# A change to a kernel

A Trainium2 kernel in raw Bass. Each change is traced through the code before it is run; then its result is given, and at the end why.

## The inputs

From the reference program:

~~~python
D_MODEL = 1024
BATCH = 1
SEQ = 256
DEPTH = 2
N_MIXERS = 2
PLE_DIM = 256
FFN_HIDDEN = ((8 * D_MODEL // 3 + 255) // 256) * 256
DA_HEADS = 8
DA_HEAD_DIM = D_MODEL // (2 * DA_HEADS)
Q_BLOCK = 128
NA_HEADS = 16
NA_HEAD_DIM = D_MODEL // NA_HEADS
GRID_W = 64
NA_KR = 8
NA_KC = 16
NORM_EPS = 1e-6
SUBLN_EPS = 1e-5
N_EVEN = (DEPTH + 1) // 2
N_ODD = DEPTH // 2
HEAD_DIM = 64
CONV_W = 3
A_W = D_MODEL // 2
B_W = D_MODEL - A_W
POOL_WINDOWS = (2, 4, 8, 16)
N_POOL = len(POOL_WINDOWS)
POOL_G = B_W // N_POOL
EV_IN_W = 3 * A_W + B_W
MIX_W = A_W + B_W
H_FOX = D_MODEL // (2 * HEAD_DIM)
H_MOBA = D_MODEL // (2 * HEAD_DIM)
H_ATT = H_FOX + H_MOBA
ATT_W = H_ATT * HEAD_DIM
OD_IN_W = 3 * ATT_W + H_FOX
ATTN_SCALE = HEAD_DIM ** -0.5
FOX_Q_BLOCK = 128
MOBA_BLOCK = 256
MOBA_TOPK = 3
MOBA_Q_CHUNK = 32
T5_BUCKETS = 32
T5_MAX_DIST = 128
FORGET_BIAS_INIT = 2.0
D_FF = 2816
RMS_EPS = 1e-6
_drawn_inputs = setup_inputs
def setup_inputs(seed=0):
    out = dict(first_inputs(seed))
    for name, value in second_inputs(seed + 1).items():
        if name != "x":
            out[name + "_2"] = value
    return out
def setup_inputs(seed=0):
    import zlib
    import numpy as np
    out = dict(_drawn_inputs(seed))
    spreads = {}
    factors = {'norm_ple': 5.121,
     'da_lambda_k1': 8.0,
     'da_lambda_q2': 8.0,
     'na_b_qkv': 3.552,
     'ffn_conv_b_2': 7.629}
    for name, (base, spread) in spreads.items():
        noise = np.random.default_rng([zlib.crc32(name.encode()), seed]).standard_normal(out[name].shape)
        drawn = base * np.exp(spread * noise) if base else spread * noise
        out[name] = jnp.asarray(drawn.astype(out[name].dtype))
    for name, factor in factors.items():
        out[name] = (out[name] * factor).astype(out[name].dtype)
    return out
~~~

## The kernel

This version passes the check below. Parts that the changes do not touch are left out, as marked.

~~~python
from contextlib import ExitStack
import numpy as np
import concourse.bass as bass
from concourse import mybir
F32 = mybir.dt.float32
F32R = mybir.dt.float32r
ALU = mybir.AluOpType
ACT = mybir.ActivationFunctionType
X = mybir.AxisListType.X
P = 128
D = 1024
S = 256
KT = D // P
# ... lines 14 to 26 left out
CHUNK = KT * 256
# ... lines 28 to 32 left out
COL_SUBLN = 32 + 8 * FT
# ... lines 34 to 37 left out
F_W = 64
# ... lines 39 to 66 left out
NORMS = ("mix0", "ffn0", "ple0", "mix1", "ffn1", "ple1", "mix2", "ffn2", "mix3", "ffn3")
NORM = {name: n for n, name in enumerate(NORMS)}
# ... lines 69 to 71 left out
XBUF = {"mix0": 0, "ffn0": 1, "ple0": 1, "mix1": 0, "ffn1": 1, "ple1": 1, "mix2": 0, "ffn2": 0,
# ... lines 73 to 83 left out
ATTENTIONS = (("qk0", "wo0", "v0"), ("qk1", "wo1", "v1"), ("qk3", "wo3", "v3"))
# ... lines 85 to 102 left out
def mixer_kernel(nc, w, cols, consts, evconst, out):
    with ExitStack() as ctx:
# ... lines 105 to 108 left out
        raw = sb("raw", [P, RING, CHUNK])
        whi = sb("whi", [P, RING, CHUNK], F32R)
        wlo = sb("wlo", [P, RING, CHUNK], F32R)
        h = sb("h", [P, KT, S])
        with ExitStack() as c:
            xs = [sb(f"x{i}", [P, KT, 2, S], F32R, c) for i in range(2)]
# ... lines 115 to 169 left out
        x0_in = [sem(f"x0_in{p}") for p in range(4)]
        w0_in = [sem(f"w0_in{a}") for a in range(4)]
        w1_in = [sem(f"w1_in{a}") for a in range(2)]
        first_x = sem("first_x")
        piece_hi = sem("piece_hi")
        xg_ok = sem("xg_ok")
        first_hi = sem("first_hi")
        first_lo = sem("first_lo")
        w_in = [sem(f"w_in{i}") for i in range(RING)]
        w_hi = sem("w_hi")
# ... lines 180 to 199 left out
        x_hi = sem("x_hi")
        x_lo = sem("x_lo")
# ... lines 202 to 267 left out
        def gamma(name, k):
            if name == "mix2":
                return gmid[:, k:k + 1]
            return gcol[:, GAM[name] + k:GAM[name] + k + 1]
# ... lines 272 to 289 left out
        def other(name):
            return xs[1 - XBUF[name]]
        def scaled_pair(p):
            return probT[:, p % 2, :].rearrange("p (k t) -> p k t", k=2)
        def p_parts(layer):
            b = other(f"ple{layer}")
            return spare[1 - XBUF[f"ple{layer}"]][:, 2, :, :], b[:, 0:2, 0, :], b[:, 0:2, 1, :]
# ... lines 297 to 316 left out
        def x_source(p):
            return w["x"][2 * p * P:(2 * p + 2) * P, :].rearrange("(k p) t -> p k t", p=P)
        def first_piece(t, q):
            if q < 4:
                return t[:, 0, 512 * q:512 * (q + 1)]
            return t[:, 1, D * (q - 4):D * (q - 3)]
        def chunk_slots(name, i):
            c = START[name] + i
            if KIND[name] in "TG":
                return [slot2(raw, c)[:, a:a + 1, :] for a in range(2)]
            s8 = slot8(raw, c, F_W if name == "f3" else 256)
# ... lines 328 to 357 left out
        block = ctx.enter_context(nc.Block())
        @block.sync
        def _(sp):
            def load_x(p):
                sp.dma_start(h[:, 2 * p:2 * p + 2, :], x_source(p)).then_inc(x0_in[p], 16)
            def load_chunk(name, i):
                src, dst = chunk_sources(name, i), chunk_slots(name, i)
                c = START[name] + i
# ... lines 366 to 374 stand in the diff
                sp.dma_start(dst[a], src[a]).then_inc(w1_in[a], 16)
            load_x(2)
            load_x(3)
            load_chunk("v0", 2)
            def ffn_chunk(name):
                c0 = START[name]
                def load(turn, jj):
                    j = RING * turn + jj
                    sp.wait_ge(w_lo, c0 - RING + 1 + j)
                    for a in range(2):
                        src = w[name][a][:, bass.ds(P * j, P)].rearrange("(k p) n -> p k n", p=P)
                        sp.dma_start(slot8(raw, c0 + jj)[:, :, P * a:P * (a + 1)], src
                                     ).then_inc(w_in[(c0 + jj) % RING], 16)
                return load
            for name, kind, n in PLAN:
                if name[:3] == "ffn":
                    ffn_chunks(sp, ffn_chunk(name))
                    continue
                for i in range(n):
                    c = START[name] + i
                    if c >= RING:
                        sp.wait_ge(w_lo, c - RING + 1)
                        load_chunk(name, i)
                    if c == RING:
                        sp.dma_start(cst[:], consts[:, 0:NCONST]).then_inc(const_in, 16)
                        sp.dma_start(col[:], cols).then_inc(const_in, 16)
                        sp.dma_start(lamv[:], w["lam"].partition_broadcast(P)).then_inc(lam_in, 16)
                    if c == RING + 1:
                        sp.dma_start(dist[:], consts[:, NCONST:C_NEAR]).then_inc(dist_in, 16)
            for q in (0, 1, 3, 2):
                if q == 2:
                    sp.wait_ge(out_ac, 1)
                else:
                    sp.wait_ge(out_ok, (1, 2, 0, 3)[q])
                t, n = q // 2, q % 2
                sp.dma_start(out[t * P:(t + 1) * P, n * 512:(n + 1) * 512], y_part(q)
                             ).then_inc(store, 16)
            sp.wait_ge(store, 16 * 4)
        @block.gpsimd
        def _(gp):
# ... lines 415 to 422 left out
            nc.gpsimd.tensor_tensor(gmid[:], fin, gcol[:, GAM["mix2"]:GAM["mix2"] + KT], ALU.mult)
            nc.gpsimd.tensor_scalar(gsc[:], fin, D ** -0.5, None, ALU.mult).then_inc(gmid_ok, 1)
            def rstd(name):
                n = NORM[name]
# ... lines 427 to 436 left out
            rstd("mix0")
            gp.wait_ge(const_in, 32)
            link(nc.gpsimd.tensor_scalar(col[:, COL_BQK:COL_BQK + 8], col[:, COL_BQK:COL_BQK + 8],
                                         0.125, None, ALU.mult))
            nc.gpsimd.tensor_scalar(pcol(COL_SUBLN), pcol(COL_SUBLN), 1.0 - LAM_INIT, None,
                                    ALU.mult).then_inc(cst_ok, 1)
            def load_neighbourhood(h0):
                gp.dma_start(nab[:, h0:h0 + 2, :], w["rpb"][:, h0:h0 + 2, :]).then_inc(nab_in, 16)
            for layer in range(2):
                if layer == 0:
                    for j in range(PAIRS):
                        gp.wait_ge(o_sq, j + 1)
                        link(nc.gpsimd.tensor_scalar(ostat[:, 1, j, :], ostat[:, 0, j, :],
                                                     1.0 / P, SUBLN_EPS, ALU.mult, ALU.add))
# ... lines 451 to 491 left out
            for head in range(8):
                for t in range(TT):
                    off, n = span(2, t)
                    ins = nc.gpsimd.tensor_tensor(fbias[:, head, off:off + n],
                                                  causal[:, off:off + n], fkey[:, head, 0:n],
                                                  ALU.subtract)
# ... lines 498 to 506 left out
        def _(ac):
# ... lines 508 to 512 left out
            def split(c, turn=0):
# ... lines 514 to 519 left out
                nc.scalar.copy(whi[:, c % RING, 0:n], raw[:, c % RING, 0:n]).then_inc(w_hi, 1)
            def split_first(q):
                ac.wait_ge(w0_in[q] if q < 4 else w1_in[q - 4], 16)
                nc.scalar.copy(first_piece(whi, q), first_piece(raw, q)
                               ).then_inc(w_hi if q in (3, 5) else first_hi, 1)
            def split_third():
                ac.wait_ge(w_in[2], 32)
                for kk in range(2):
                    nc.scalar.copy(slot2(whi, 2)[:, kk, :], slot2(raw, 2)[:, kk, :]
                                   ).then_inc(w_hi if kk else first_hi, 1)
# ... lines 530 to 532 left out
            def split_p(layer):
                praw, phi, _ = p_parts(layer)
                ac.wait_ge(p_in, 16 * (layer + 1))
                nc.scalar.copy(phi, praw).then_inc(p_hi, 1)
            def h_ready(name, p):
# ... lines 538 to 540 left out
                else:
                    ac.wait_ge(x0_in[p], 16)
            def take_x(name, p):
                h_ready(name, p)
                if name == "mix1":
# ... lines 546 to 549 left out
                    nc.scalar.copy(xs[XBUF[name]][:, 2 * p:2 * p + 2, 0, :],
                                   xg[:, 2 * p:2 * p + 2, :]).then_inc(x_hi, 2)
                    return
                for k in range(2 * p, 2 * p + 2):
                    nc.scalar.activation(xs[XBUF[name]][:, k, 0, :], h[:, k, :], ACT.Copy,
                                         scale=gamma(name, k)).then_inc(x_hi, 1)
# ... lines 556 to 569 left out
            def scaled_by_gamma(k0):
                for k in range(k0, k0 + 4):
                    ins = nc.scalar.activation(xg[:, k, :], h[:, k, :], ACT.Copy,
                                               scale=gamma("mix0", k))
# ... lines 574 to 579 left out
            def copy_out(name, i):
                c, at = START[name] + i, qk_tile(name, i)
                ac.wait_ge(w_used, c + 1)
                scale = 0.125 if i % 2 == 0 else 1.0
# ... lines 584 to 589 left out
                if name == "qk3":
                    nc.scalar.activation(qkT[:, at:at + 2, :], ps[:, b0:b0 + 2, S:2 * S], ACT.Copy,
                                         scale=scale).then_inc(qk_half, 1)
# ... lines 593 to 595 left out
                for f in range(2):
                    ins = nc.scalar.activation(qkT[:, at + f, :], bank(b0 + f)[:, S:2 * S],
                                               ACT.Identity, bias=pcol(COL_BQK + at + f),
                                               scale=scale)
                ins.then_inc(qk_half, 1)
            def attention(a):
                base, units = SC_BASE[a], UNITS
                qk, wo, _ = ATTENTIONS[a]
                ob = xs[O_BUF]
# ... lines 605 to 626 left out
                def take_o(j):
                    if a == 0:
# ... lines 629 to 631 left out
                        nc.scalar.activation(ob[:, j, 0, :], bank(7)[:, S:2 * S], ACT.Copy,
                                             scale=pcol(COL_SUBLN)).then_inc(mix_hi, 1)
# ... lines 634 to 663 left out
            def ffn(layer):
# ... lines 665 to 669 left out
                def hi(turn, jj):
# ... lines 671 to 682 left out
                def chunk(turn, jj):
# ... lines 684 to 686 left out
                    if conv:
# ... lines 688 to 697 left out
                        nc.scalar.activation(acc[:, jj, :], gu[:, jj, 0, :], ACT.Identity,
                                             bias=col[:, bass.ds(COL_CONVB[layer - 2] + j, 1)],
                                             scale=tap).then_inc(conv_a, 1)
                        if one:
                            silu(*one)
                        if two:
                            hi(*two)
# ... lines 705 to 712 left out
                    if one:
                        hi(*one)
                ffn_chunks(ac, chunk)
                if conv:
                    silu(FT // RING, 0)
                    hi(FT // RING - 1, RING - 1)
                hi(FT // RING, 0)
# ... lines 720 to 724 left out
            def final():
                for q in range(4):
                    if q < 3:
                        ac.wait_ge(part_out, FOURTH["down3"] + q + 1)
                    else:
                        ac.wait_ge(w_used, last("down3") + 1)
                    nc.scalar.activation(fsq(q), bank(q), ACT.Square, scale=D ** -0.5,
                                         accum_out=fsum[:, q:q + 1]).then_inc(fsq_ok, 1)
                ac.wait_ge(frstd_ok, 2)
                ac.wait_ge(fhg_ok, 3)
# ... lines 735 to 752 stand in the diff
            split_first(4)
            split_first(5)
            take_x("mix0", 2)
            take_x("mix0", 3)
            for p in range(2):
                squares("mix0", p)
            split_third()
            for p in range(2, 4):
                squares("mix0", p)
# ... lines 762 to 800 left out
            def pool_hi(g0):
                ac.wait_ge(pool_out, g0 + 2)
                for g in range(g0, g0 + 2):
                    ins = nc.scalar.activation(eb[:, 4 + g, 0, :], bank(EVOUT_BANKS[g])[:, 0:S],
                                               ACT.Copy, scale=pcol(COL_PSCALE + g))
# ... lines 806 to 829 left out
            link(nc.scalar.activation(osb_f(prob)[0], osb_f(prob)[0], ACT.Exp, scale=-1.0))
# ... lines 831 to 841 left out
        def _(ve):
# ... lines 843 to 847 left out
            def split(c, turn=0):
                if c >= NCHUNKS:
                    return
                ve.wait_ge(w_hi, c + 1 + RING * turn)
                n = width(c)
                nc.vector.tensor_tensor(wlo[:, c % RING, 0:n], raw[:, c % RING, 0:n],
                                        whi[:, c % RING, 0:n].bitcast(F32), ALU.subtract
                                        ).then_inc(w_lo, 1)
            def half_split(c, part):
                ve.wait_ge(w_hi, c + 1)
                n = width(c) // 2
                cs = slice(part * n, (part + 1) * n)
                ins = nc.vector.tensor_tensor(wlo[:, c % RING, cs], raw[:, c % RING, cs],
                                              whi[:, c % RING, cs].bitcast(F32), ALU.subtract)
# ... lines 862 to 873 stand in the diff
            def split_third():
                for kk in range(2):
# ... lines 876 to 882 stand in the diff
            def splits(name, skip=0):
                for i in range(COUNT[name] - skip):
                    split(START[name] + i + RING)
            def split_p(layer):
                praw, phi, plo = p_parts(layer)
# ... lines 888 to 893 stand in the diff
                    pair = slice(2 * p, 2 * p + 2)
                    ve.wait_ge(x_hi, 8 * n + 2 * p + 2)
                    nc.vector.tensor_tensor(x[:, pair, 1, :], xg[:, pair, :],
                                            x[:, pair, 0, :].bitcast(F32), ALU.subtract
# ... lines 898 to 908 stand in the diff
                if n == MID:
                    link(nc.vector.tensor_scalar(tiny[:, 8:10], ss[:, 0:2], NORM_EPS, None,
                                                 ALU.add))
                    nc.vector.scalar_tensor_tensor(
                        out=tiny[:, 10:12], in0=tiny[:, 8:10], scalar=NORM_EPS, in1=ss[:, 2:4],
                        op0=ALU.mult, op1=ALU.add).then_inc(mean_ok, 1)
                    return
                nc.vector.tensor_scalar(tiny[:, 8:10], ss[:, 0:2], NORM_EPS, None, ALU.add
                                        ).then_inc(mean_ok, 1)
            def rows_of_r(name):
                n = NORM[name]
# ... lines 920 to 925 left out
            def take_r(name):
                ve.wait_ge(r_out, NORM[name] + 1)
# ... lines 928 to 932 left out
            def add_square(name, p):
                total = ssum[:, 0, :]
                ve.wait_ge(sq_ok, 4 * NORM[name] + p + 1)
# ... lines 936 to 960 left out
            def take_v(a):
                name = ATTENTIONS[a][2]
                for t in range(TT):
                    for n in range(2):
# ... lines 965 to 970 left out
                        if a == 1:
                            ve.wait_ge(vbias_in, 16)
                            ins = nc.vector.scalar_tensor_tensor(
                                out=to, in0=src, scalar=tiny[:, 6 + t:7 + t],
                                in1=vbias[:, n * 512:(n + 1) * 512], op0=ALU.mult, op1=ALU.add)
                        else:
                            ins = nc.vector.tensor_scalar(to, src, tiny[:, 6 + t:7 + t], None,
                                                          ALU.mult)
                        ins.then_inc(v_ok, 1)
            def updates(wname, banks, name):
# ... lines 981 to 983 left out
                for p in range(4):
                    if p < 3:
                        update(wname, banks, name, p + 1)
                    lo_x(name, p)
# ... lines 988 to 995 left out
            def copy_out(i):
# ... lines 997 to 1003 left out
                nc.vector.tensor_tensor(dst, src, over2(rst[:]), ALU.mult).then_inc(copied, 1)
            def scaled(a, p):
                name = ("mix0", "mix1", "mix3")[a]
# ... lines 1007 to 1010 left out
                if a < 2:
                    nc.vector.tensor_tensor(scaled_pair(p), xg[:, 2 * p:2 * p + 2, :],
                                            over2(rst[:]), ALU.mult).then_inc(xn_ok, 1)
                    return
                for f in range(2):
                    k = 2 * p + f
                    ins = nc.vector.scalar_tensor_tensor(
                        out=scaled_pair(p)[:, f, :], in0=h[:, k, :], scalar=gamma(name, k),
                        in1=rst[:], op0=ALU.mult, op1=ALU.mult)
                ins.then_inc(xn_ok, 1)
            def scaled_lo(a, p):
                x = xs[N_BUF][:, 2 * p:2 * p + 2, :, :]
                ve.wait_ge(xn_hi, 4 * a + p + 1)
                nc.vector.tensor_tensor(x[:, :, 1, :], scaled_pair(p), x[:, :, 0, :].bitcast(F32),
                                        ALU.subtract).then_inc(xn_lo, 1)
            def lambdas():
                ve.wait_ge(lam_in, 16)
                for i in range(2):
                    ins = nc.vector.tensor_tensor_reduce(
                        out=onrm[:, 0, i * DH:(i + 1) * DH], in0=lamv[:, 2 * i, :],
                        in1=lamv[:, 2 * i + 1, :], scale=1.0, scalar=0.0, op0=ALU.mult,
                        op1=ALU.add, accum_out=tiny[:, i:i + 1])
                    ins.then_inc(lam_sum, 1)
            def values(a):
                name, mix = ATTENTIONS[a][2], ("mix0", "mix1", "mix3")[a]
# ... lines 1036 to 1062 left out
            def attention(a):
                base, units = SC_BASE[a], UNITS
                qk, wo, _ = ATTENTIONS[a]
# ... lines 1066 to 1150 left out
                def lo_out(j):
                    ve.wait_ge(mix_hi, MIX_BASE[wo] + j + 1)
                    if a == 0:
                        ins = nc.vector.scalar_tensor_tensor(
                            out=ob[:, j, 1, :], in0=bank(7)[:, S:2 * S], scalar=pcol(COL_SUBLN),
                            in1=ob[:, j, 0, :].bitcast(F32), op0=ALU.mult, op1=ALU.subtract)
                    else:
                        at = pair_at(a, j)
                        ins = nc.vector.tensor_tensor(ob[:, at, 1, :], bank(7)[:, 0:S],
                                                      ob[:, at, 0, :].bitcast(F32), ALU.subtract)
# ... lines 1161 to 1164 left out
                if a == 0:
                    ve.wait_ge(lam_exp, 1)
                    link(nc.vector.tensor_tensor(tiny[:, 5:6], tiny[:, 3:4], tiny[:, 2:3],
                                                 ALU.subtract))
                    link(nc.vector.tensor_scalar(tiny[:, 4:5], tiny[:, 5:6], -LAM_INIT, None,
                                                 ALU.add))
                def add_halves(i):
# ... lines 1172 to 1174 left out
                    nc.vector.scalar_tensor_tensor(
                        out=dst, in0=ps[:, b0:b0 + 2, 0:S], scalar=0.125 if i % 2 == 0 else 1.0,
                        in1=dst, op0=ALU.mult, op1=ALU.add).then_inc(copied, 1)
                for s in range(STEPS):
# ... lines 1179 to 1197 left out
                    elif 3 <= s < STEPS - 1:
# ... lines 1199 to 1204 left out
            def ffn(layer):
# ... lines 1206 to 1210 left out
                def lo(turn, jj):
                    j = RING * turn + jj
                    ve.wait_ge(hid_hi, base + 1 + j)
                    nc.vector.tensor_tensor(hid[:, bass.ds(j, 1), 1, :], value(jj),
                                            hid[:, bass.ds(j, 1), 0, :].bitcast(F32), ALU.subtract
                                            ).then_inc(hid_lo, 1)
                def mul(turn, jj):
# ... lines 1218 to 1220 left out
                    nc.vector.tensor_tensor(at, at, gu[:, jj, 1, :], ALU.mult).then_inc(mul_ok, 1)
                def taps(turn, jj):
# ... lines 1223 to 1227 left out
                    nc.vector.scalar_tensor_tensor(
                        out=a[:, 1:S], in0=gu[:, jj, 0, 0:S - 1], scalar=tap(1),
                        in1=a[:, 1:S], op0=ALU.mult, op1=ALU.add).then_inc(conv_b, 1)
                    ve.wait_ge(conv_b, n)
                    nc.vector.scalar_tensor_tensor(
                        out=a[:, 2:S], in0=gu[:, jj, 0, 0:S - 2], scalar=tap(0),
                        in1=a[:, 2:S], op0=ALU.mult, op1=ALU.add).then_inc(conv_ok, 1)
                def chunk(turn, jj):
# ... lines 1236 to 1240 left out
                    if conv:
# ... lines 1242 to 1245 left out
                        nc.vector.tensor_tensor(g, g, over2(rst[:]), ALU.mult).then_inc(gu_ok, 1)
# ... lines 1247 to 1252 left out
                        if two:
                            lo(*two)
# ... lines 1255 to 1257 left out
                    if two:
                        lo(*two)
# ... lines 1260 to 1263 left out
                    nc.vector.tensor_tensor(g, g, over2(rst[:]), ALU.mult).then_inc(gu_ok, 1)
# ... lines 1265 to 1270 left out
                lo(FT // RING - 1, RING - 1)
                lo(FT // RING, 0)
            def down(layer, name):
                for i in range(12):
                    if i % 3 == 2:
# ... lines 1276 to 1278 left out
                        hp = h[:, 2 * p:2 * p + 2, :]
                        link(nc.vector.tensor_tensor(hp, ps[:, b0:b0 + 2, 0:S], hp, ALU.add))
                        nc.vector.tensor_tensor(hp, ps[:, b0:b0 + 2, S:2 * S], hp, ALU.add
                                                ).then_inc(h_ok, 1)
                        lo_x(name, p)
                        if p:
                            add_square(name, p)
                        if p == 3:
# ... lines 1287 to 1300 stand in the diff
            lo_x("mix0", 2)
            lo_x("mix0", 3)
            add_square("mix0", 1)
            split_third()
            add_square("mix0", 2)
            add_square("mix0", 3)
            fold_squares("mix0")
            for layer in range(2):
# ... lines 1309 to 1320 left out
                for i in range(4):
                    ve.wait_ge(w_used, START[gate] + i + 1)
                    src = bank(GATE_BANKS[i]).rearrange("p (f t) -> p f t", f=2)
                    nc.vector.tensor_tensor(gu[:, i % RING, :, :], src, over2(rst[:]), ALU.mult
# ... lines 1325 to 1327 left out
                    if i and layer == 0:
                        lo_x(target, i - 1)
# ... lines 1330 to 1332 left out
                    link(nc.vector.tensor_tensor(gu_gate(i), bank(PROJ_BANKS[i]), gu_gate(i),
                                                 ALU.mult))
                    nc.vector.tensor_tensor(hpair(i), gu_gate(i), hpair(i), ALU.add
                                            ).then_inc(h_ok, 1)
                    if layer:
                        lo_x(target, i)
                split(last(gate) + RING)
                if layer == 0:
                    lo_x(target, 3)
# ... lines 1342 to 1353 left out
            def pooling():
# ... lines 1355 to 1363 left out
                for g in range(2):
                    window = pool[:, 1 + g, g:4:2, 16:16 + S]
                    link(nc.vector.tensor_tensor(window, window, icnt[:, g:4:2, :], ALU.mult))
                    nc.vector.tensor_tensor(window, window, pool[:, 0, g:4:2, 16:16 + S],
                                            ALU.subtract).then_inc(pool_ok, 1)
# ... lines 1369 to 1379 left out
            def pool_lo(g0):
                ve.wait_ge(mix_hi, MIX_BASE["evout"] + 1 + g0 // 2)
                for g in range(g0, g0 + 2):
                    ins = nc.vector.scalar_tensor_tensor(
                        out=eb[:, 4 + g, 1, :], in0=bank(EVOUT_BANKS[g])[:, 0:S],
                        scalar=pcol(COL_PSCALE + g), in1=eb[:, 4 + g, 0, :].bitcast(F32),
                        op0=ALU.mult, op1=ALU.subtract)
                ins.then_inc(mix_lo, 1)
            def final_first(k0):
                for k in range(k0, k0 + 4):
                    ins = nc.vector.scalar_tensor_tensor(
                        out=h[:, k, :], in0=h[:, k, :], scalar=gamma("fin1", k), in1=r1,
                        op0=ALU.mult, op1=ALU.mult)
# ... lines 1393 to 1404 left out
            link(nc.vector.tensor_tensor(cval[:], z[:, 4:8, :], z[:, 8:12, :], ALU.mult))
            for tap in range(3):
                for i in range(4):
                    wc = pcol(COL_EVCONV + 3 * i + 2 - tap)
                    if tap == 0:
                        ins = nc.vector.tensor_scalar(ya[:, i, :], cval[:, i, :], wc, None,
                                                      ALU.mult)
                    else:
                        ins = nc.vector.scalar_tensor_tensor(
                            out=ya[:, i, tap:S], in0=cval[:, i, 0:S - tap], scalar=wc,
                            in1=ya[:, i, tap:S], op0=ALU.mult, op1=ALU.add)
# ... lines 1416 to 1421 left out
            nc.vector.tensor_tensor(ya[:], ya[:], z[:, 0:4, :], ALU.mult).then_inc(ya_ok, 1)
            ve.wait_ge(mix_hi, MIX_BASE["evout"] + 3)
            nc.vector.tensor_tensor(eb[:, 0:4, 1, :], ya[:], eb[:, 0:4, 0, :].bitcast(F32),
                                    ALU.subtract).then_inc(mix_lo, 1)
# ... lines 1426 to 1453 left out
            def final_gamma(q):
                ve.wait_ge(fsq_ok, q + 1)
                n = q % 2
                nc.vector.tensor_tensor(hg_part(q), bank(q), gfin[:, n * 512:(n + 1) * 512],
                                        ALU.mult).then_inc(fhg_ok, 1)
# ... lines 1459 to 1474 left out
        def _(pe):
            mm = nc.tensor.matmul
            def x_ready(name, k):
                pe.wait_ge(x_lo, 8 * NORM[name] + k + 1)
# ... lines 1479 to 1511 left out
            def f_both(b, c, x, ready):
                hi, lo = slot8(whi, c), slot8(wlo, c)
# ... lines 1514 to 1521 left out
            def f_tile(b, c, f, x, between=None, turn=0):
                hi, lo = slot8(whi, c), slot8(wlo, c)
# ... lines 1524 to 1532 left out
            def f_chunk(b, c, name, fresh=False, turn=0, middle=None):
# ... lines 1534 to 1540 left out
                hi, lo = slot8(whi, c), slot8(wlo, c)
# ... lines 1542 to 1549 left out
            def f_pair(banks, c, name):
                x = xs[XBUF[name]]
                for k0, k1 in ((0, 4), (4, 6), (6, KT)):
                    for i in range(2):
                        hi, lo = slot8(whi, c + i), slot8(wlo, c + i)
                        pe.wait_ge(w_lo, c + i + 1)
                        for k in range(k0, k1):
                            x_ready(name, k)
                            for f in range(2):
                                cs = slice(f * P, (f + 1) * P)
                                ins = three(bank(banks[i])[:, f * S:(f + 1) * S], hi[:, k, cs],
                                            lo[:, k, cs], x[:, k, :, :], k == 0 and f == 0,
# ... lines 1562 to 1564 left out
            def wide_both(banks, c, x, ready):
                hi, lo = slot8(whi, c), slot8(wlo, c)
                pe.wait_ge(w_lo, c + 1)
                def by_hi(k, f):
                    return mm(bank(banks[f]), hi[:, k, f * P:(f + 1) * P],
                              x[:, k, :, :].rearrange("p a t -> p (a t)"),
                              start=k == 0, stop=k == KT - 1)
                def by_lo(k, f):
                    return mm(bank(banks[f])[:, 0:S], lo[:, k, f * P:(f + 1) * P], x[:, k, 0, :],
# ... lines 1574 to 1580 left out
            def wide_tile(b, c, f, x, between):
                hi, lo = slot8(whi, c), slot8(wlo, c)
                pe.wait_ge(w_lo, c + 1)
                dst, cs = bank(b), slice(f * P, (f + 1) * P)
                def by_hi(k):
                    return mm(dst, hi[:, k, cs], x[:, k, :, :].rearrange("p a t -> p (a t)"),
                              start=k == 0, stop=k == KT - 1)
                def by_lo(k):
                    return mm(dst[:, 0:S], lo[:, k, cs], x[:, k, 0, :], start=False, stop=False)
# ... lines 1590 to 1598 left out
            def wide_chunk(banks, c, x, nk, fresh=None, turn=0, start=True, stop=True,
                           middle=None, lo_first=False, opened_by_lo=False):
                hi, lo = slot8(whi, c), slot8(wlo, c)
                pe.wait_ge(w_lo, c + 1 + RING * turn)
                cols = [slice(f * P, (f + 1) * P) for f in range(2)]
                def by_hi(k, f, first, end):
                    return mm(bank(banks[f]), hi[:, k, cols[f]],
                              x[:, k, :, :].rearrange("p a t -> p (a t)"),
                              start=first, stop=end, skip_group_check=opened_by_lo)
                def by_lo(k, f, first, end):
                    return mm(bank(banks[f])[:, 0:S], lo[:, k, cols[f]], x[:, k, 0, :],
                              start=first, stop=end, skip_group_check=opened_by_lo)
                if fresh:
                    for k in range(nk - 1):
                        x_ready(fresh, k)
# ... lines 1614 to 1617 left out
                    x_ready(fresh, nk - 1)
# ... lines 1619 to 1624 left out
                for at, product in enumerate((by_lo, by_hi) if lo_first else (by_hi, by_lo)):
                    for f in range(2):
                        for k in range(nk):
                            if middle and at == 1 and f == 0 and k == 4:
                                middle()
                            ins = product(k, f, start and at == 0 and k == 0,
                                          stop and at == 1 and k == nk - 1)
                ins.then_inc(w_used, 1)
            def g_tile(banks, c, kk, d, x, start, stop):
                hi, lo = slot2(whi, c), slot2(wlo, c)
                ds = slice(d * P, (d + 1) * P)
                return three(bank(banks[d // 2])[:, (d % 2) * S:(d % 2 + 1) * S], hi[:, kk, ds],
                             lo[:, kk, ds], x, start, stop)
# ... lines 1638 to 1648 left out
            def g_last(name, banks, x, ds, between=None):
                c = last(name)
                pe.wait_ge(w_lo, c + 1)
                for d in ds:
# ... lines 1653 to 1658 left out
                    elif d % 2 == 1:
                        ins.then_inc(part_out, 1)
            def g_row(name, banks, kk, x, between):
                c = last(name)
                pe.wait_ge(w_lo, c + 1)
                for d in range(KT):
# ... lines 1665 to 1669 left out
                    elif kk == 1 and d % 2 == 1:
                        ins.then_inc(part_out, 1)
            def first_chunk(x, hi, lo, v_banks):
                def product(part, weights, kk, n, start):
                    cs = slice(n * 512, (n + 1) * 512)
                    for t in range(TT):
                        ins = mm(bank(v_banks[2 * t + n]), x[:, kk, part, t * P:(t + 1) * P],
                                 weights[:, kk, cs], start=start, stop=False)
                    return ins
# ... lines 1679 to 1702 stand in the diff
                v_banks = V_BANKS[("v0", "v1", "v3").index(name)]
                if NORM[xname]:
                    pe.wait_ge(h_ok, 4 * (NORM[xname] - 1) + 3)
                for i in range(4):
                    c = START[name] + i
                    hi, lo = slot2(whi, c), slot2(wlo, c)
                    if c > 2:
                        pe.wait_ge(w_lo, c + 1)
                    def piece(kk, t, n):
# ... lines 1712 to 1714 left out
                        mm(dst, x[:, k, 0, ts], hi[:, kk, cs], start=(k == 0), stop=False)
                        mm(dst, x[:, k, 0, ts], lo[:, kk, cs], start=False, stop=False)
                        return mm(dst, x[:, k, 1, ts], hi[:, kk, cs], start=False, stop=end)
                    if c == 0:
                        first_chunk(x, hi, lo, v_banks)
                        continue
                    if i < 3:
                        for kk in range(2):
                            x_ready(xname, 2 * i + kk)
# ... lines 1724 to 1740 left out
                    x_ready(xname, KT - 1)
# ... lines 1742 to 1748 left out
            def ffn(layer):
                name = f"ffn{layer}"
                c0 = START[name]
                def chunk(turn, jj):
# ... lines 1753 to 1756 left out
                    elif jj:
                        pe.wait_ge(h_ok, 4 * NORM[name])
# ... lines 1759 to 1763 left out
                    wide_chunk(b, c0 + jj, xs[XBUF[name]], KT, name if fresh else None,
                               turn, middle=middle, lo_first=jj == 1, opened_by_lo=jj == 1)
                ffn_chunks(pe, chunk)
            def down(layer, name):
                base = FT * layer
                for i in range(12):
# ... lines 1770 to 1774 left out
                    if part == 0 and g >= 2:
                        pe.wait_ge(h_ok, 4 * (NORM[name] - 1) + g - 1)
# ... lines 1777 to 1781 left out
            def down_t():
                n_chunks = COUNT["down3"]
                for i in range(n_chunks):
                    c = START["down3"] + i
                    hi, lo = slot2(whi, c), slot2(wlo, c)
                    pe.wait_ge(w_lo, c + 1)
                    pe.wait_ge(hid_lo, 3 * FT + 2 * i + 2)
                    def piece(kk, t, n):
# ... lines 1790 to 1792 left out
                        mm(dst, hid[:, f, 0, ts], hi[:, kk, cs], start=False, stop=False)
                        mm(dst, hid[:, f, 0, ts], lo[:, kk, cs], start=False, stop=False)
                        return mm(dst, hid[:, f, 1, ts], hi[:, kk, cs], start=False, stop=end)
# ... lines 1796 to 1807 left out
            def attention(a):
                base, units = SC_BASE[a], UNITS
                qk, wo, _ = ATTENTIONS[a]
                x, ob = xs[N_BUF], xs[O_BUF]
# ... lines 1812 to 1827 left out
                def transposes(u):
# ... lines 1829 to 1833 left out
                    for kt in range(TT):
                        for t in range(TT):
# ... lines 1836 to 1838 left out
                            elif kt * P >= n:
# ... lines 1840 to 1883 left out
                def halfway(s):
# ... lines 1885 to 1892 left out
                    elif s % 2 == 1 and 0 <= j <= PAIRS:
# ... lines 1894 to 1897 left out
                    elif s % 2 == 0 and 0 <= j - 1 < PAIRS:
# ... lines 1899 to 1901 left out
                for s in range(STEPS):
# ... lines 1903 to 1912 left out
                    if s < 16:
                        i = s // 2
                        if a:
# ... lines 1916 to 1920 left out
                            elif a == 2 or s > 1:
# ... lines 1922 to 1928 left out
                        elif s > 1:
                            f_tile(QK_BANKS[i % 3], START[qk] + i, s % 2, x, between)
                    else:
# ... lines 1932 to 1937 left out
                            g_row(wo, WO_BANKS[wo], kk, ob[:, at + kk, :, :], between)
                        elif i < 3:
                            g_piece(wo, WO_BANKS[wo], i, kk, ob[:, at + kk, :, :], between,
                                    last_copy if s == 16 else None)
                        else:
                            g_last(wo, WO_BANKS[wo], [ob[:, at, :, :], ob[:, at + 1, :, :]],
                                   range(4 * kk, 4 * kk + 4), between)
                    if s % 2 == 0 and 0 <= j - 1 < PAIRS:
# ... lines 1946 to 1952 stand in the diff
                t_op(f"v{layer}", mix)
                attention(layer)
                ffn(layer)
                down(layer, ple)
                pe.wait_ge(p_lo, layer + 1)
                pe.wait_ge(h_ok, 4 * (NORM[ple] - 1) + 3)
                c, pb = START[f"proj{layer}"], other(ple)
# ... lines 1960 to 1965 left out
                for i in range(4):
                    if i == 1:
                        pe.wait_ge(h_ok, 4 * NORM[ple])
# ... lines 1969 to 2002 left out
            hi, lo = slot8(whi, c, F_W), slot8(wlo, c, F_W)
            for k in range(KT):
                if k % 2 == 0:
                    pe.wait_ge(xn_lo, 4 * 2 + k // 2 + 1)
                ins = three(bank(F3_BANK)[0:F_W, 0:S], hi[:, k, :], lo[:, k, :],
                            xs[N_BUF][:, k, :, :], k == 0, k == KT - 1)
# ... lines 2009 to 2035 left out
def constants():
# ... lines 2037 to 2041 left out
    qc, _, kc, _ = near_places()
# ... lines 2043 to 2123 left out
~~~

## The check

Each version is built for the chip and then run in the instruction-level simulator with its race detector on. The run must end, and the outputs must be finite and agree with the reference within bounds. A version can fail by a data race, a semaphore race, a deadlock, NaN or inf, wrong values, a read of memory that it has not written, or a refusal by the build. The simulator fills memory that was never written with NaN and refuses most reads of bytes that still belong to an earlier tile.

## Change 1, to the kernel above

~~~diff
--- before.py
+++ after.py
@@ -366,9 +366,15 @@
                 for a in range(2):
                     sp.dma_start(dst[a], src[a]).then_inc(w_in[c % RING], 16)
             src, dst = chunk_sources("v0", 0), chunk_slots("v0", 0)
-            for a in range(4):
+            def load_first(a):
                 cs = slice((a % 2) * 512, (a % 2 + 1) * 512)
                 sp.dma_start(dst[a // 2][:, :, cs], src[a // 2][:, :, cs]).then_inc(w0_in[a], 16)
+            sp.dma_start(h[:, 0, :], x_source(0)[:, 0, :]).then_inc(first_x, 16)
+            load_first(0)
+            load_first(1)
+            sp.dma_start(h[:, 1, :], x_source(0)[:, 1, :]).then_inc(x0_in[0], 16)
+            load_first(2)
+            load_first(3)
             load_x(1)
             src, dst = chunk_sources("v0", 1), chunk_slots("v0", 1)
             for a in range(2):
@@ -735,18 +741,16 @@
                 nc.scalar.activation(y_part(2), hg_part(2), ACT.Copy, scale=final_rstd(1)
                                      ).then_inc(out_ac, 1)
             nc.scalar.dma_start(gcol[:], w["gammas"]).then_inc(gcol_in, 16)
-            nc.scalar.dma_start(h[:, 0, :], x_source(0)[:, 0, :]).then_inc(first_x, 16)
-            nc.scalar.dma_start(h[:, 1, :], x_source(0)[:, 1, :]).then_inc(x0_in[0], 16)
             ac.wait_ge(ones_ok, 1)
             nc.scalar.copy(sums[:, 0, :], ones[:, 0:TT])
             ac.wait_ge(gcol_in, 16)
-            for k in range(2):
-                if k:
-                    ac.wait_ge(x0_in[0], 16)
-                else:
-                    ac.wait_ge(first_x, 16)
-                nc.scalar.activation(xs[XBUF["mix0"]][:, k, 0, :], h[:, k, :], ACT.Copy,
-                                     scale=gamma("mix0", k)).then_inc(x_hi, 1)
+            ac.wait_ge(first_x, 16)
+            nc.scalar.activation(xs[XBUF["mix0"]][:, 0, 0, :], h[:, 0, :], ACT.Copy,
+                                 scale=gamma("mix0", 0)).then_inc(x_hi, 1)
+            split_first(1)
+            ac.wait_ge(x0_in[0], 16)
+            nc.scalar.activation(xs[XBUF["mix0"]][:, 1, 0, :], h[:, 1, :], ACT.Copy,
+                                 scale=gamma("mix0", 1)).then_inc(x_hi, 1)
             split_first(2)
             split_first(3)
             take_x("mix0", 1)
@@ -862,12 +866,12 @@
                 if part:
                     ins.then_inc(w_lo, 1)
             def split_first(q):
-                if q < 2:
-                    ve.wait_ge(piece_hi, q + 1)
+                if q == 0:
+                    ve.wait_ge(piece_hi, 1)
                 elif q in (3, 5):
                     ve.wait_ge(w_hi, 1 + (q == 5))
                 else:
-                    ve.wait_ge(first_hi, q // 2)
+                    ve.wait_ge(first_hi, (0, 1, 2, 0, 3)[q])
                 nc.vector.tensor_tensor(first_piece(wlo, q), first_piece(raw, q),
                                         first_piece(whi, q).bitcast(F32), ALU.subtract
                                         ).then_inc(w_lo if q in (3, 5) else first_lo, 1)
@@ -876,7 +880,7 @@
                     if kk:
                         ve.wait_ge(w_hi, 3)
                     else:
-                        ve.wait_ge(first_hi, 3)
+                        ve.wait_ge(first_hi, 4)
                     nc.vector.tensor_tensor(slot2(wlo, 2)[:, kk, :], slot2(raw, 2)[:, kk, :],
                                             slot2(whi, 2)[:, kk, :].bitcast(F32), ALU.subtract
                                             ).then_inc(w_lo if kk else first_lo, 1)
@@ -888,6 +892,13 @@
                 ve.wait_ge(p_hi, layer + 1)
                 nc.vector.tensor_tensor(plo, praw, phi.bitcast(F32), ALU.subtract
                                         ).then_inc(p_lo, 1)
+            def lo_x_tile(name, k):
+                x = xs[XBUF[name]]
+                ve.wait_ge(x_hi, 8 * NORM[name] + k + 1)
+                nc.vector.scalar_tensor_tensor(
+                    out=x[:, k, 1, :], in0=h[:, k, :], scalar=gamma(name, k),
+                    in1=x[:, k, 0, :].bitcast(F32), op0=ALU.mult, op1=ALU.subtract
+                    ).then_inc(x_lo, 1)
             def lo_x(name, p):
                 n, x = NORM[name], xs[XBUF[name]]
                 if name == "mix1":
@@ -898,11 +909,7 @@
                                             ).then_inc(x_lo, 2)
                     return
                 for k in range(2 * p, 2 * p + 2):
-                    ve.wait_ge(x_hi, 8 * n + k + 1)
-                    nc.vector.scalar_tensor_tensor(
-                        out=x[:, k, 1, :], in0=h[:, k, :], scalar=gamma(name, k),
-                        in1=x[:, k, 0, :].bitcast(F32), op0=ALU.mult, op1=ALU.subtract
-                        ).then_inc(x_lo, 1)
+                    lo_x_tile(name, k)
             def means(name):
                 n, ss = NORM[name], bank(SS)
                 ve.wait_ge(ss_out, n + 1)
@@ -1287,14 +1294,15 @@
                             fold_squares(name)
                     split(START[f"down{layer}"] + i + RING)
             nc.vector.memset(ones[:], 1.0).then_inc(ones_ok, 1)
-            for q in range(2):
-                ve.wait_ge(w0_in[q], 16)
-                nc.vector.tensor_copy(first_piece(whi, q), first_piece(raw, q)
-                                      ).then_inc(piece_hi, 1)
-            for q in range(4):
-                split_first(q)
+            ve.wait_ge(w0_in[0], 16)
+            nc.vector.tensor_copy(first_piece(whi, 0), first_piece(raw, 0)).then_inc(piece_hi, 1)
             ve.wait_ge(gcol_in, 16)
-            lo_x("mix0", 0)
+            lo_x_tile("mix0", 0)
+            split_first(0)
+            split_first(1)
+            lo_x_tile("mix0", 1)
+            split_first(2)
+            split_first(3)
             lo_x("mix0", 1)
             split_first(4)
             split_first(5)
@@ -1679,24 +1687,22 @@
                 for kk in range(2):
                     pe.wait_ge(x_hi, kk + 1)
                     for n in range(2):
-                        if kk == 0:
-                            pe.wait_ge(piece_hi, n + 1)
-                        elif n == 0:
-                            pe.wait_ge(first_hi, 1)
+                        if (kk, n) == (0, 0):
+                            pe.wait_ge(piece_hi, 1)
+                        elif (kk, n) == (1, 1):
+                            pe.wait_ge(w_hi, 1)
                         else:
-                            pe.wait_ge(w_hi, 1)
+                            pe.wait_ge(first_hi, kk + 1)
                         product(0, hi, kk, n, kk == 0)
-                for kk in range(2):
+                        if n == 0:
+                            x_ready("mix0", kk)
+                        product(1, hi, kk, n, False)
                     for n in range(2):
                         if (kk, n) == (1, 1):
                             pe.wait_ge(w_lo, 1)
                         else:
                             pe.wait_ge(first_lo, 2 * kk + n + 1)
-                        product(0, lo, kk, n, False)
-                for kk in range(2):
-                    x_ready("mix0", kk)
-                    for n in range(2):
-                        ins = product(1, hi, kk, n, False)
+                        ins = product(0, lo, kk, n, False)
                 ins.then_inc(w_used, 1)
             def t_op(name, xname):
                 x = xs[XBUF[xname]]
@@ -1946,7 +1952,7 @@
                         if a == 0:
                             transposes(j - 1)
             pe.wait_ge(ones_ok, 1)
-            for _ in range(14):
+            for _ in range(9):
                 mm(bank(0)[:, 0:P], ones[:], ones[:], start=True, stop=True)
             for layer in range(2):
                 mix, ple, gate = f"mix{layer}", f"ple{layer}", f"gate{layer}"
~~~

### Trace

1. Hunks in order.
- sync: `load_first(a)` replaces the loop. `h[:, 0, :]` (`first_x`) and `h[:, 1, :]` (`x0_in[0]`) are now loaded from this queue, interleaved with pieces 0 to 3 (`w0_in`).
- scalar: the two `h` DMAs go. The two-trip loop is unrolled, with `split_first(1)` between the tiles.
- vector `split_first` and `split_third`: new thresholds on `piece_hi` and `first_hi`.
- vector `lo_x_tile`: factored out of `lo_x`.
- vector start: only piece 0 is copied here. The order becomes tile 0 low, splits 0 and 1, tile 1 low, splits 2 and 3.
- tensor `first_chunk`: new waits and product order over the four `v_banks`.
- tensor warm-up: 14 matmuls into bank 0 become 9.

2. Does the closure in `load_first` see the right `src, dst`? Both names belong to the enclosing sync function and are rebound at `src, dst = chunk_sources("v0", 1), chunk_slots("v0", 1)`. All four calls stand above that line and read chunk 0. For a=0..3, `dst[a // 2]` with `cs` gives kk 0,0,1,1 and columns 0-511, 512-1023, 0-511, 512-1023, each with its own `w0_in[a]`. These are the same slices as before. `load_chunk` has its own locals.

3. Are the moved `h` loads complete and legal? The expressions are unchanged, DRAM to SBUF, and each raises its own semaphore by 16. The Trainium skill's DMA page says that completion is not FIFO per issuing engine and that only the full 16 means landed. ACT waits `first_x` at 16 before reading tile 0, and `x0_in[0]` at 16 before tile 1. No count is shared between two transfers. `load_x(1)`, 2 and 3 use `x0_in[1..3]`, and `load_x(0)` is not called in the printed lines, so `x0_in[0]` gets one increment of 16. Nothing earlier on the sync queue waits, so these loads always issue.

4. The `first_hi` increments on ACT: `split_first(1)` gives 1, since q=1 is not in (3, 5) and `w0_in[1]` is awaited. `split_first(2)` gives 2. `split_first(3)` gives `w_hi` 1. `take_x("mix0", 1)` touches only `x_hi`. `split_first(4)` gives `first_hi` 3, `split_first(5)` gives `w_hi` 2, and `split_third` gives `first_hi` 4 then `w_hi` 3. One engine makes every increment, so a wait has one meaning.

5. The vector waits against that. q=0 waits `piece_hi` 1, its own copy. q=1 takes tuple entry 1, so 1. q=2 takes entry 2, so 2. q=3 waits `w_hi` 1. q=4 takes entry 4, which is 3. q=5 waits `w_hi` 2. Third, kk=0, waits `first_hi` 4, and kk=1 waits `w_hi` 3. All agree exactly; q=3 never indexes the tuple because `elif q in (3, 5)` comes first.

6. The vector start no longer waits on `w0_in[1]`, yet `split_first(1)` reads raw piece 1. ACT awaited `w0_in[1]` before the copy that raised `first_hi` to 1, so that wait covers both raw and `whi` piece 1. Piece 0 keeps its own `ve.wait_ge(w0_in[0], 16)`. The writer of `whi` piece 1 is now ACT alone: the vector copy for q=1 is gone, so there is no double write.

7. `lo_x_tile("mix0", 0)` reads `gcol`, `h[:, 0, :]` and the high part. `ve.wait_ge(gcol_in, 16)` stands before it, and `x_hi >= 1` follows ACT's `first_x` wait. Tile 1 waits `x_hi` 2, after ACT's `x0_in[0]` wait. `x_lo` then goes 1, 2, and `lo_x("mix0", 1)` makes 3 and 4. `lo_x` still defines `n` for its "mix1" branch, and operands are those of the old loop body.

8. Tensor waits in `first_chunk`, kk=0: `x_hi` 1; n=0 waits `piece_hi` 1; `x_ready("mix0", 0)` waits `x_lo` 1; n=1 goes to the else arm, `first_hi` 1, which is piece 1. Then `first_lo` 1 and 2. kk=1: `x_hi` 2; n=0 waits `first_hi` 2, piece 2; `x_lo` 2; n=1 waits `w_hi` 1, piece 3. Then `first_lo` 3 and `w_lo` 1. The vector order of `first_lo` is q=0, 1, 2 giving 1, 2, 3, then q=3 giving `w_lo` 1. Each product reads only what its waits cover. The n=1 low-x product is covered by the n=0 `x_ready`.

9. PSUM groups: bank `v_banks[2 * t + n]` is distinct for each (t, n), and a 512-column fp32 output fills one bank. The PSUM page says that a `first_mm` clears the bits of its whole bank over the quadrants written. `start` is true only for kk=0 in `product(0, hi, ...)`, first in each bank: n=0 opens t=0 and t=1 banks, then its low-x products accumulate there; n=1 opens the other two afterwards. No later start hits an opened bank. The set of products over kk, n is complete: x high with w high, x low with w high, x high with w low, each four times. The final `ins` is the last product at kk=1, n=1, and `w_used` rises once. The PE page says that matmuls complete in program order, so the mark covers them all.

10. Could the new order cross-block? PE needs `x_lo` 1 before `first_hi` 1. Vector's chain is memset, piece 0 copy, `gcol_in`, `x_hi` 1. ACT reaches `x_hi` 1 after `ones_ok` (the memset), `gcol_in` and `first_x`, none of which needs vector's later work or PE. ACT's `split_first(1)` needs only a DMA. Vector's splits need ACT's later items, which need only DMAs. No cycle appears.

11. Slot 0 reuse: sync waits `w_lo` 1 before reloading raw slot 0. That increment comes from q=3, after vector's q=0..2 on a strict FIFO engine, and ACT's reads of raw pieces 1 to 3 precede the hi signals that vector awaited. Moving piece 1 to ACT is covered by `first_hi` 1.

12. Hidden users of `first_hi`: the tensor waits for chunks 1 and 2 (`if c > 2` excludes them) are in left-out lines. A threshold on `first_hi` there would now be one short. The printed `piece` interleaves hi and lo in its first two matmuls, and the `first_lo` numbering (q=4 gives 4, third gives 5) is unchanged, so waits on the low parts would still hold. What stands there is not guessed.

13. Warm-up: nine matmuls of `ones` behind `ones_ok` write bank 0, and no printed line reads the result. Any later group there starts with `start=True` on the same in-order queue. The count 9 feeds no semaphore.

14. Weighing: all printed counts agree, no cycle, and the sum only changes order. The riskiest new access is the vector and tensor read of `whi` piece 1 now written by ACT; it is closed by `first_hi` at 1 through `(0, 1, 2, 0, 3)[q]` and `pe.wait_ge(first_hi, kk + 1)`. The remaining doubt is an unseen wait on the renumbered `first_hi`, which would show as a race. The forecast is a pass.

Verdict before the run: it passes the check (chance of passing: 90 in 100).

### Result

The version passed the check. It also gave the right result on a Trainium2 chip.

## Why change 1 passed

A near version failed with a data race:

~~~text
RaceCondition: Single-core race (core 0)
READ(whi) without proper synchronization with prior op WRITE(whi) which is Activation instruction #6, but this READ is only synchronized with Activation instructions through #5.
Prior Instruction I-823 : ACT TensorCopy wait:S[w0_in2]>=16 out=[dt.float32r@whi_set+1024:[[6144, 128], [1, 512]]] in=[dt.float32@raw_set+1024:[[6144, 128], [1, 512]]]  update:S[first_hi]++1
[cut]
~~~

From that version to this one:

~~~diff
--- before.py
+++ after.py
@@ -1693,5 +1693,5 @@
                             pe.wait_ge(w_hi, 1)
                         else:
-                            pe.wait_ge(first_hi, kk + n)
+                            pe.wait_ge(first_hi, kk + 1)
                         product(0, hi, kk, n, kk == 0)
                         if n == 0:
~~~

The easiest place to break is the renumbered `first_hi`. ACT now copies piece 1 as well as piece 2, so `first_hi` reaches 1 after `split_first(1)` and 2 only after `split_first(2)`. PE has two waits in the else arm: (kk, n) = (0, 1) reads `whi` piece 1, and (1, 0) reads piece 2. `pe.wait_ge(first_hi, kk + 1)` gives 1 and 2, which match.

The near version's `kk + n` gives 1 for both. At (1, 0) PE would read piece 2 with only piece 1's copy covered, plus the `x_hi` wait at 2 for the activation of tile 1. The message names the unordered write: an ACT copy waiting `w0_in2` at 16, writing `whi_set+1024`, 512 columns, and raising `first_hi`. That is `first_piece(whi, 2)`, with the read ordered only through ACT instruction #5 while the write is #6. The reader's engine is not printed; it is likely PE, since only its wait differs.

The rule comes from the code and the message: a counting wait must reach the increment of the very write it covers, or a later one that covers that write too. The passing run agrees, and the chip also gave the right result.

The trace in hindsight. The forecast was right. Step 8 decided it: "n=0 waits `first_hi` 2, piece 2", backed by the counts in step 4. Step 13 rests on left-out lines: "Any later group there starts with `start=True`" is not shown for every group, as the printed `down_t` matmuls use `start=False` and their opener is left out. Step 12 left open an unseen tensor wait on `first_hi` for chunks 1 and 2; the pass with the race detector on shows that no read there was left uncovered in this run.

To carry over. When a copy moves to another engine and so adds an increment to a shared counting semaphore, recount every threshold on it and evaluate computed ones such as `kk + 1` for each loop pair that reaches them, against the piece actually read.
